# A change to a kernel

A Trainium2 kernel in raw Bass for eight cores. Each change is traced through the code before it is run; then its result is given, and at the end why.

## The inputs

From the reference program:

~~~python
D_MODEL = 1024
BATCH = 1
SEQ = 2048
DEPTH = 1
CHUNK = 64
HEAD_DIM = 64
ROPE_THETA = 10000.0
EPS = 1e-6
NEG_INF = -1e30
SWA_Q_HEADS = 8
SWA_KV_HEADS = 2
SWA_GROUP = SWA_Q_HEADS // SWA_KV_HEADS
SWA_WINDOW = 128
SWA_WINDOW_CHUNKS = SWA_WINDOW // CHUNK
SWA_Q_W = SWA_Q_HEADS * HEAD_DIM
SWA_KV_W = SWA_KV_HEADS * HEAD_DIM
SGU_GROUPS = 4
SGU_GROUP_WIDTH = 64
SGU_WIDTH = SGU_GROUPS * SGU_GROUP_WIDTH
SGU_BLOCK = 128
MEM_LEN = 256
MEM_HEADS = 4
MEM_WIDTH = MEM_HEADS * HEAD_DIM
N_BRANCHES = 3
D_FF = 4 * D_MODEL
IN_COLS = SWA_Q_W + 2 * SWA_KV_W + 2 * SGU_WIDTH + MEM_WIDTH
MIX_WIDTH = SWA_Q_W + SGU_WIDTH + MEM_WIDTH
IN_SPLITS = (SWA_Q_W, SWA_Q_W + SWA_KV_W, SWA_Q_W + 2 * SWA_KV_W,
             SWA_Q_W + 2 * SWA_KV_W + 2 * SGU_WIDTH)
kernel_name = 'hybrid_chunk_causal_gated_block'
_drawn_inputs = setup_inputs
def setup_inputs(seed: int = 0) -> dict:
    key = jax.random.key(seed)
    ks = jax.random.split(key, 24)
    f32 = jnp.float32
    nrm = lambda k, shp, scale: jax.random.normal(k, shp, f32) * scale
    gain = lambda k, shp: 1.0 + 0.02 * jax.random.normal(k, shp, f32)
    x = jax.random.normal(ks[0], (BATCH, SEQ, D_MODEL), f32)
    mem = jax.random.normal(ks[1], (BATCH, MEM_LEN, D_MODEL), f32)
    offset = jax.random.randint(ks[2], (BATCH,), 0, 65536, dtype=jnp.int32)
    positions = (offset[:, None] + jnp.arange(SEQ, dtype=jnp.int32)[None, :]).astype(jnp.int32)
    w_branch = jnp.concatenate([
        nrm(ks[13], (DEPTH, SWA_Q_W, D_MODEL), SWA_Q_W ** -0.5),
        nrm(ks[14], (DEPTH, SGU_WIDTH, D_MODEL), SGU_WIDTH ** -0.5),
        nrm(ks[15], (DEPTH, MEM_WIDTH, D_MODEL), MEM_WIDTH ** -0.5)], axis=1)
    return {
        'x': x,
        'mem': mem,
        'positions': positions,
        'attn_norm_g': gain(ks[3], (DEPTH, D_MODEL)),
        'w_in': nrm(ks[4], (DEPTH, D_MODEL, IN_COLS), D_MODEL ** -0.5),
        'swa_sinks': nrm(ks[5], (DEPTH, SWA_Q_HEADS), 1.0),
        'sgu_ln_g': gain(ks[6], (DEPTH, SGU_WIDTH)),
        'sgu_ln_b': nrm(ks[7], (DEPTH, SGU_WIDTH), 0.02),
        'sgu_w_s': nrm(ks[8], (DEPTH, SGU_GROUPS, SGU_BLOCK, SGU_BLOCK), SGU_BLOCK ** -0.5),
        'sgu_b_s': 1.0 + nrm(ks[9], (DEPTH, SGU_GROUPS, SGU_BLOCK), 0.1),
        'mem_norm_g': gain(ks[10], (DEPTH, D_MODEL)),
        'w_mem_kv': nrm(ks[11], (DEPTH, D_MODEL, 2 * MEM_WIDTH), D_MODEL ** -0.5),
        'w_gate': nrm(ks[12], (DEPTH, D_MODEL, N_BRANCHES * D_MODEL), D_MODEL ** -0.5),
        'b_gate': nrm(ks[16], (DEPTH, N_BRANCHES * D_MODEL), 0.02),
        'w_branch': w_branch,
        'w_out': nrm(ks[17], (DEPTH, D_MODEL, D_MODEL), D_MODEL ** -0.5),
        'ffn_norm_g': gain(ks[18], (DEPTH, D_MODEL)),
        'w_ff1': nrm(ks[19], (DEPTH, D_MODEL, D_FF), D_MODEL ** -0.5),
        'w_ff2': nrm(ks[20], (DEPTH, D_FF, D_MODEL), D_FF ** -0.5),
        'final_norm_g': gain(ks[21], (D_MODEL,)),
    }
def setup_inputs(seed=0):
    import zlib
    import numpy as np
    out = dict(_drawn_inputs(seed))
    spreads = {}
    factors = {'attn_norm_g': 4.737,
     'swa_sinks': 64.0,
     'sgu_ln_g': 22.508,
     'sgu_ln_b': 21.743,
     'mem_norm_g': 8.0,
     'b_gate': 8.0,
     'ffn_norm_g': 12.668,
     'final_norm_g': 7.593,
     'sgu_b_s': 3.725}
    for name, (base, spread) in spreads.items():
        noise = np.random.default_rng([zlib.crc32(name.encode()), seed]).standard_normal(out[name].shape)
        drawn = base * np.exp(spread * noise) if base else spread * noise
        out[name] = __import__('jax').numpy.asarray(drawn.astype(out[name].dtype))
    for name, factor in factors.items():
        out[name] = (out[name] * factor).astype(out[name].dtype)
    return out
~~~

## The kernel

This version passes the check below. Parts that the changes do not touch are left out, as marked.

~~~python
import concourse.bass as bass
from concourse import mybir
from contextlib import ExitStack
F32 = mybir.dt.float32
F32R = mybir.dt.float32r
I32 = mybir.dt.int32
ACT = mybir.ActivationFunctionType
ALU = mybir.AluOpType
AX = mybir.AxisListType
CORES = 8
P = 128
D = 1024
KC = D // P
SEQ = 2048
T = SEQ // CORES
CH = 64
HALO = CH
TH = HALO + T
# ... lines 19 to 26 left out
WINDOWS = (0, HALO, TH - P)
FIRST, TOGETHER = 4, 4
BLOCK = TH + TOGETHER * P
ATTEND = 0
Q_S, V_S, U_S, Z_S, QM_S = 4, 5, 6, 8, 10
PROJ, MEM_STRIPS, GATES, BRANCH, OUT, QUARTERS = 12, 4, 24, 8, 8, 4
# ... lines 33 to 35 left out
OUT0 = BRANCH0 + BRANCH
FF0 = OUT0 + OUT
STRIPS = FF0 + QUARTERS * 2 * KC
# ... lines 39 to 43 left out
C_BGATE = 32
C_SINK = 56
C_INVF, C_SIGN, C_HALFPI, C_MASK = 60, 61, 62, 63
GAINS = 64
C_BS = GAINS
C_LNG = C_BS + 2 * P
C_LNB = C_LNG + 256
C_WS = C_LNB + 256
C_ALL = C_WS + 4 * P
ST_MAX, ST_NEGM, ST_SINKEXP, ST_SUM, ST_RDEN = 0, 4, 8, 12, 16
ST_BN, ST_LN, ST_LNRSTD = 20, 32, 36
ST_MS, ST_RSTD, ST_MEM_MS, ST_MEM_RSTD, ST_Y_MS, ST_Y_RSTD = 40, 44, 48, 50, 52, 54
ST_X1_SUM, ST_R2, ST_Y_SUM = 56, 58, 60
ST_QSCALE = 48 + 16
TWO_PI_PARTS = (6.28125, 0.00193023681640625, 5.062669515609741e-06, 7.6936233e-09)
ROUND = 12582912.0
def build(nc, xw, memT, early, weights, small, gfin, yT):
    ctx = ExitStack()
    with ctx:
        def sb(name, shape, dt=F32):
            return ctx.enter_context(nc.sbuf_tensor(name, shape, dt))
        def sem(name):
            return ctx.enter_context(nc.semaphore(name))
        H = sb("H", [P, 2 * KC * TH], F32R)
# ... lines 68 to 74 stand in the diff
        XW = sb("XW", [P, GAINS + KC * BLOCK])
        mem_x = sb("mem_x", [P, KC * MEM])
        G = sb("G", [P, GATES * T])
        C = sb("C", [P, C_ALL - GAINS])
        HB = sb("HB", [P, GATES])
        EARLY = sb("EARLY", [P, TH + P], I32)
        POS, ident = EARLY[:, 0:TH], EARLY[:, TH:TH + P].bitcast(F32)
        ang, turns, COS, SIN = (sb(n, [P, TH]) for n in ("ang", "turns", "COS", "SIN"))
        x_rows, x_rstd_bc = sb("x_rows", [P, 3 * P]), sb("x_rstd_bc", [P, TH])
        mem_rows, mem_rstd_bc = sb("mem_rows", [P, MEM]), sb("mem_rstd_bc", [P, MEM])
        k_raw, k_rot, v_raw = sb("k_raw", [P, TH]), sb("k_rot", [P, TH]), sb("v_raw", [P, TH])
        z_raw, z_y, z_g = sb("z_raw", [P, 4 * T]), sb("z_y", [P, 4 * T]), sb("z_g", [P, 4 * T])
        qm = sb("qm", [P, 2 * T])
        KM, VM = sb("KM", [P, 2 * MEM]), sb("VM", [P, MT * 256])
        v_tok = sb("v_tok", [P, NCH * P])
        probsT, ff_rows = sb("probsT", [P, 1024]), sb("ff_rows", [P, 4 * T])
        st = sb("st", [P, 66])
        neg_sink = sb("neg_sink", [P, 4])
        mh, one = sb("mh", [P, 1]), sb("one", [P, 1])
        PS = ctx.enter_context(nc.psum_tensor("PS", [P, 8 * 512], F32))
        def bank(i, n=512, o=0):
            return PS[:, 512 * i + o:512 * i + o + n]
        blocks = XW[:, GAINS:GAINS + KC * BLOCK].rearrange("p (k c) -> p k c", c=BLOCK)
        col = lambda c, n=1: XW[:, c:c + n] if c < GAINS else C[:, c - GAINS:c - GAINS + n]
        f32 = lambda ap: ap.bitcast(F32)
        x_at = lambda k, t0=0: XW[:, GAINS + k * BLOCK + t0:GAINS + k * BLOCK + TH]
# ... lines 101 to 104 left out
        x_sq, mem_sq = G[:, 0:KC * TH], G[:, KC * TH:KC * TH + KC * MEM]
        term = [z_raw[:, 0:3 * T], z_y[:, 0:3 * T]]
        ln_v, mixed = q_rot[:, 0:NT, :], q_rot[:, 2:4, :]
        x1 = G[:, 0:KC * T]
        x2 = G[:, KC * T:2 * KC * T].rearrange("p (t c) -> p t c", t=NT)
        x1_tok = G[:, 2 * KC * T:3 * KC * T].rearrange("p (t c) -> p t c", t=NT)
        gain_row = mem_x[:, 0:D]
        probs = [mem_x[:, j * 1024:(j + 1) * 1024] for j in range(2)]
        low_side = [q_rot[:, j, :] for j in range(2)]
        summed = [q_raw[:, j, :] for j in range(2)]
        hid = [q_raw[:, 2 + j, :] for j in range(2)]
        warm = z_y[:, 0:T]
        scores = PS[:, 1024:2048].rearrange("p (c k) -> p c k", k=256)
        raw_loaded = [sem(f"raw_loaded{j}") for j in range(RAW_SLOTS)]
        first_loaded = [sem(f"first_loaded{k}") for k in range(KC)]
        mem_loaded = [sem(f"mem_loaded{j}") for j in range(2)]
        y_stored = [sem(f"y_stored{j}") for j in range(4)]
        gain_loaded = sem("gain_loaded")
        early_loaded, rest_loaded = (sem(n) for n in ("early_loaded", "rest_loaded"))
        names = """half_hi half_lo w_hi w_lo strip_done act_evicted dve_evicted setup hb_ready power_set warm_set
            x_hi h_ready x_squared x_sum x_stat x_ms x_rstd x_rows_ready x_spread x_rstd_ready
            mem_hi mem_ready mem_squared mem_sum mem_stat mem_ms mem_rstd mem_rows_ready mem_spread mem_rstd_ready
            angle_step angle trig rope_scaled q_scaled k_swapped k_step k_ready q_swapped q_step q_ready
            v_turned v_copied z_step z_y_ready z_tanh z_ready
# ... lines 129 to 135 stand in the diff
        def place(h):
            return 2 * (h % 2) + h // 2
        def acc(half, t):
            return bank(4 + 2 * half + t)
        ff1_strip = lambda q, j: FF0 + q * 2 * KC + j
        ff2_strip = lambda q, m: FF0 + q * 2 * KC + KC + m
        hidden = lambda q: (M_hi, M_lo) if q % 2 == 0 else (O_hi, O_lo)
        def dve_evictions(s):
            return s - V_S + 1 - (MEM0 - QM_S if s >= MEM0 else 0)
        y_part = lambda j: x2[:, j // 2, 512 * (j % 2):512 * (j % 2 + 1)]
        program = ctx.enter_context(nc.Block())
        @program.sync
        def _(sp):
            def load(s):
                if s >= FIRST + RAW_SLOTS:
                    sp.wait_ge(sig["w_lo"], s - RAW_SLOTS - FIRST + 1)
                sp.dma_start(RAW[s % RAW_SLOTS][:], weights[s - FIRST, :, :]).then_inc(raw_loaded[s % RAW_SLOTS], 16)
            half = KC * MEM // 2
            for k in range(KC):
                part = slice(GAINS + k * BLOCK if k else 0, GAINS + (k + 1) * BLOCK)
                sp.dma_start(XW[:, part], xw[:, part]).then_inc(first_loaded[k], 16)
            load(4)
            load(5)
            sp.dma_start(EARLY[:], early[:, :]).then_inc(early_loaded, 16)
            for s in range(6, 10):
                load(s)
            for j in range(2):
                part = slice(j * half, (j + 1) * half)
                sp.dma_start(mem_x[:, part], memT[:, part]).then_inc(mem_loaded[j], 16)
                load(10 + j)
            for s in range(12, FF0 + 4):
# ... lines 167 to 171 left out
            for s in range(FF0 + 4, STRIPS):
# ... lines 173 to 179 left out
        def _(pe):
            def product(s, k, out, hi, lo, start, stop, shared=False):
                w = slice(k * P, (k + 1) * P)
                wh, wl = W_hi[s % W_SLOTS][:, w], W_lo[s % W_SLOTS][:, w]
                pe.matmul(out, wh, hi, start=start, stop=False, skip_group_check=shared)
                pe.matmul(out, wh, lo, start=False, stop=False, skip_group_check=shared)
                return pe.matmul(out, wl, hi, start=False, stop=stop, skip_group_check=shared)
            def strip(s, out, src, pitch, first, width):
                pe.wait_ge(sig["w_lo"], s - HALVED + 1)
                for k in range(KC):
                    t = slice(k * pitch + first, k * pitch + first + width)
                    last = product(s, k, out, src[0][:, t], src[1][:, t], k == 0, k == KC - 1)
                last.then_inc(sig["strip_done"], 1)
# ... lines 193 to 201 left out
            def by_token(s, half, out, src, pitch, first, ready=None):
                pe.wait_ge(sig["w_lo"], s - HALVED + 1)
                for i in range(KC // 2):
                    k = half * KC // 2 + i
                    if ready:
                        pe.wait_ge(ready, k + 1)
                    w = slice(256 * i, 256 * (i + 1))
                    wh, wl = W_hi[s % W_SLOTS][:, w], W_lo[s % W_SLOTS][:, w]
                    for t in range(2):
                        tokens = slice(k * pitch + first + t * P, k * pitch + first + (t + 1) * P)
                        hi, lo = src[0][:, tokens], src[1][:, tokens]
# ... lines 213 to 216 left out
                last.then_inc(sig["strip_done"], 1)
# ... lines 218 to 223 left out
            def token_stat(src, out, starts, name):
                for j, t in enumerate(starts):
                    last = pe.matmul(out[:, j:j + 1], src[:, t:t + P], one[:], start=True, stop=True)
                last.then_inc(name, 1)
            H_both, M_both = (H_hi, H_lo), (M_hi, M_lo)
            def first_strips():
                for k in range(KC):
# ... lines 231 to 233 left out
                    for i in range(TOGETHER):
                        w = slice((k % 2 * TOGETHER + i) * P, (k % 2 * TOGETHER + i + 1) * P)
                        t = slice(k * TH + (HALO if i else 0), (k + 1) * TH)
# ... lines 237 to 240 left out
                    if k % 2:
                        last.then_inc(sig["strip_done"], 1)
            def proj(s):
                if s >= V_S:
                    bank_free(s)
                at, width = (0, TH) if s == V_S else (HALO, T)
                strip(s, bank(4 if s == Q_S else s % 2, width), H_both, TH, at, width)
# ... lines 248 to 266 left out
            for j in range(2):
                by_token(Z_S + j, j, bank(4), H_both, TH, HALO)
# ... lines 269 to 274 left out
            for j in range(2):
                by_token(MEM0 + j, j, bank(5), M_both, MEM, 0, sig["mem_ready"])
# ... lines 277 to 279 left out
            for s in range(MEM0 + 2, GATE0):
                bank_free(s)
                strip(s, bank(s % 2, MEM), M_both, MEM, 0, MEM)
            def swa_scores(n):
# ... lines 284 to 287 left out
                for c in (0, 2, 1, 3):
                    kv, pair = c // 2, c % 2
                    rows = slice(CH * kv, CH * kv + CH)
# ... lines 291 to 317 left out
            def mem_scores(t):
# ... lines 319 to 321 left out
                for h in range(4):
                    rows = slice(CH * (h % 2), CH * (h % 2) + CH)
# ... lines 324 to 342 left out
            for g in range(GATES):
# ... lines 344 to 353 left out
                for t in range(NT):
                    if g == 12 + ATTEND + 4 * t:
                        mem_scores(t)
                    if g == 15 + ATTEND + 4 * t:
                        mem_turn(t)
                    if g == 17 + ATTEND + 4 * t:
                        mem_pv(t)
                s = GATE0 + g
                bank_free(s)
                strip(s, bank(s % 2, T), H_both, TH, HALO, T)
            pe.wait_ge(sig["p_ready"], (NCH + NT))
            pe.wait_ge(sig["probsT_copied"], NCH + NT)
            for m in range(BRANCH):
                s, at = BRANCH0 + m, 1024 + 1024 * (m % 2)
                if m >= 2:
                    pe.wait_ge(sig["term_ready"], m - 1)
                pe.wait_ge(sig["w_lo"], s - HALVED + 1)
                for j, (k0, k1) in enumerate(((0, 4), (4, 6), (6, 8))):
                    if m == 0:
                        if j == 1:
                            pe.wait_ge(sig["sgu_ready"], 1)
                        else:
                            pe.wait_ge(sig["o_ready"], NCH if j == 0 else NCH + NT)
                    for k in range(k0, k1):
# ... lines 378 to 392 stand in the diff
                            pe.wait_ge(sig["w_lo"], s + j - HALVED + 1)
# ... lines 394 to 412 stand in the diff
                for j in range(KC):
# ... lines 414 to 426 stand in the diff
                for half in range(2):
                    for t in range(NT):
                        for j in range(4):
                            at = (4 * half + j) * T + t * P
                            last = turn(acc(half, t)[:, j * P:(j + 1) * P], x1[:, at:at + P])
                        last.then_inc(sig["x1_turned"], 1)
            def ff2(q):
                hi, lo = hidden(q)
                if q == 0:
                    pe.wait_ge(sig["x1_copied"], 4)
                def part(m, t):
                    s, half, pair = ff2_strip(q, m), m // 4, m % 4
                    wh, wl = W_hi[s % W_SLOTS], W_lo[s % W_SLOTS]
                    pe.wait_ge(sig["w_lo"], s - HALVED + 1)
                    for i in range(2):
                        k = 2 * pair + i
                        if half == 0 and t == 0:
                            pe.wait_ge(sig["hid_ready"], q * KC + k + 1)
                        tokens, cols = slice(k * T + t * P, k * T + (t + 1) * P), slice(512 * i, 512 * (i + 1))
                        begin, end = q == 0 and k == 0, q == QUARTERS - 1 and k == KC - 1
                        pe.matmul(acc(half, t), hi[:, tokens], wh[:, cols], start=begin, stop=False)
                        pe.matmul(acc(half, t), hi[:, tokens], wl[:, cols], start=False, stop=False)
                        last = pe.matmul(acc(half, t), lo[:, tokens], wh[:, cols], start=False, stop=end)
                    if t == 0 and q == QUARTERS - 1 and pair == 3:
                        last.then_inc(sig["first_done"], 1)
                    if t == 1:
                        last.then_inc(sig["strip_done"], 1)
# ... lines 454 to 464 left out
        def _(act):
            def split_hi(s):
# ... lines 467 to 469 left out
                act.wait_ge(sig["strip_done"], s - W_SLOTS + 1)
                act.activation(W_hi[s % W_SLOTS][:], RAW[s % RAW_SLOTS][:], ACT.Copy).then_inc(sig["w_hi"], 1)
            def mean_square(src, c, n, name):
                act.activation(st[:, c:c + n], src, ACT.Copy, scale=1.0 / D, bias=EPS).then_inc(name, 1)
            def mem_hi(k):
                t = slice(k * MEM, (k + 1) * MEM)
                if k % 4 == 0:
                    act.wait_ge(mem_loaded[k // 4], 16)
                act.activation(M_hi[:, t], mem_x[:, t], ACT.Copy, scale=col(C_GMEM + k)).then_inc(sig["mem_hi"], 1)
            def x_hi(k):
                t = slice(k * TH, (k + 1) * TH)
                act.wait_ge(first_loaded[k], 16)
                act.activation(H_hi[:, t], x_at(k), ACT.Copy, scale=col(C_GATTN + k)).then_inc(sig["x_hi"], 1)
            def half_hi(k):
                j, part = k // 2, slice(k % 2 * TOGETHER * P, (k % 2 + 1) * TOGETHER * P)
                act.activation(W_hi[j][:, part], first_w(k), ACT.Copy).then_inc(sig["half_hi"], 1)
            def evict(i):
                s = FIRST - 1 if i < TOGETHER else Q_S + i - TOGETHER
                act.wait_ge(sig["strip_done"], s + 1)
                dst = q_raw[:, i - 1, :] if i else k_raw[:]
                act.activation(dst, bank(i, T if i else TH), ACT.Copy).then_inc(sig["act_evicted"], 1)
            def evict_qm(j):
                act.wait_ge(sig["strip_done"], QM_S + j + 1)
                act.activation(qm[:, j * T:(j + 1) * T], bank((QM_S + j) % 2, T), ACT.Copy).then_inc(sig["act_evicted"], 1)
            def x_square(k):
                act.activation(x_sq[:, k * TH:(k + 1) * TH], x_at(k), ACT.Square).then_inc(sig["x_squared"], 1)
            def mem_squares(j):
                t = slice(2 * j * MEM, 2 * (j + 1) * MEM)
# ... lines 498 to 513 left out
            act.activation(HB[:], col(C_BGATE, GATES), ACT.Copy, scale=0.5).then_inc(sig["hb_ready"], 1)
# ... lines 515 to 519 left out
            act.activation(x_rstd_bc[:], bank(2, TH), ACT.Copy).then_inc(sig["x_rstd_ready"], 1)
# ... lines 521 to 532 left out
            act.activation(v_tok[:], bank(5), ACT.Copy).then_inc(sig["v_copied"], 1)
# ... lines 534 to 537 left out
            act.activation(SIN[:], ang[:], ACT.Sin, scale=col(C_SIGN)).then_inc(sig["trig"], 1)
            act.activation(turns[:], ang[:], ACT.Abs).then_inc(sig["trig"], 1)
            act.wait_ge(sig["trig"], 2)
            act.activation(COS[:], turns[:], ACT.Sin, bias=col(C_HALFPI), scale=-1.0).then_inc(sig["trig"], 1)
# ... lines 542 to 551 left out
            act.activation(mem_rstd_bc[:], bank(3, MEM), ACT.Copy).then_inc(sig["mem_rstd_ready"], 1)
# ... lines 553 to 555 left out
            def gelu_tanh():
                act.wait_ge(sig["z_y_ready"], 1)
                act.activation(z_y[:], z_y[:], ACT.Tanh, scale=GELU_S).then_inc(sig["z_tanh"], 1)
            def gate_slot(g):
                split_hi(GATE0 + g + W_SLOTS)
                act.wait_ge(sig["dve_evicted"], dve_evictions(GATE0 + g))
                act.activation(G3[:, g, :], gate_in[g % 2], ACT.Tanh, bias=HB[:, g:g + 1], scale=0.5)\
                    .then_inc(sig["gate_ready"], 1)
            def swa_exps(n):
                act.wait_ge(sig["neg_max"], n + 1)
                for c in range(4):
                    act.activation(probs[n % 2][:, c * P:(c + 1) * P], scores[:, c, 0:P], ACT.Exp, scale=SCALE,
# ... lines 568 to 572 left out
            def mem_exps(t):
                act.wait_ge(sig["neg_max"], NCH + t + 1)
                for c in range(4):
                    act.activation(probs[t % 2][:, c * MEM:(c + 1) * MEM], scores[:, c, :], ACT.Exp,
                                   scale=st[:, ST_QSCALE + t:ST_QSCALE + t + 1],
                                   bias=st[:, ST_NEGM + c:ST_NEGM + c + 1],
                                   accum_out=st[:, ST_SUM + c:ST_SUM + c + 1]).then_inc(sig["exp_done"], 1)
            def turned_copy(i, width):
                act.wait_ge(sig["turned"], i + 1)
                act.activation(probsT[:, 0:width], PS[:, 2048:2048 + width], ACT.Copy).then_inc(sig["probsT_copied"], 1)
            def head_major(tile, k0, n, t0, width):
                return tile[:].rearrange("p (k t) -> p k t", t=T)[:, k0:k0 + n, t0:t0 + width]
            def swa_o(n):
                act.wait_ge(sig["pv_done"], n + 1)
                act.activation(head_major(O_hi, 0, 4, n * CH, CH), bank(7, 256).rearrange("p (s c) -> p s c", c=CH),
                               ACT.Copy).then_inc(sig["o_hi"], 1)
            def mem_o(t):
                act.wait_ge(sig["pv_done"], NCH + t + 1)
                act.activation(head_major(O_hi, 6, 2, t * P, P), bank(7, 256).rearrange("p (s c) -> p s c", c=P),
                               ACT.Copy).then_inc(sig["o_hi"], 1)
            def sgu_o():
                act.wait_ge(sig["sgu_o"], 1)
                act.activation(O_hi[:, 4 * T:6 * T].rearrange("p (j t) -> p j t", t=T), mixed, ACT.Copy).then_inc(sig["sgu_hi"], 1)
            def square_x2(half):
                for t in range(NT):
                    i, c = 2 * half + t, ST_Y_SUM + 2 * t + half
                    act.wait_ge(sig["x2_ready"], i + 1)
                    if half == 0:
                        act.wait_ge(sig["x1_sum"], NT)
                    else:
                        act.wait_ge(sig["x2_sum"], i - 1)
                    act.activation(ff_rows[:, 512 * t:512 * (t + 1)], x2[:, t, 512 * half:512 * (half + 1)], ACT.Square,
                                   scale=1.0 / 32, accum_out=st[:, c:c + 1]).then_inc(sig["x2_sum"], 1)
            for g in range(GATES):
                if g == ATTEND:
                    swa_exps(0)
                gate_slot(g)
                for n in range(NCH):
                    if g == 3 * n + 2 + ATTEND:
                        turned_copy(n, 512)
                        swa_exps(n + 1) if n + 1 < NCH else mem_exps(0)
                    if g == 3 * n + 4 + ATTEND:
                        swa_o(n)
                if g == 3 + ATTEND:
                    gelu_tanh()
                if g == 14 + ATTEND:
                    sgu_o()
                for t in range(NT):
                    if g == 14 + ATTEND + 4 * t:
                        turned_copy(NCH + t, 1024)
                    if g == 15 + ATTEND + 4 * t and t + 1 < NT:
                        mem_exps(t + 1)
                    if g == 16 + ATTEND + 4 * t:
                        mem_o(t)
            for m in range(BRANCH):
                split_hi(BRANCH0 + m + W_SLOTS)
                if m < BRANCH - 1:
# ... lines 630 to 639 stand in the diff
            def ff1(q):
                hi = hidden(q)[0]
                for j in range(KC):
                    i = q * KC + j
                    act.wait_ge(sig["strip_done"], ff1_strip(q, j) + 1)
                    if i >= 2:
                        act.wait_ge(sig["ff1_evicted"], i - 1)
                    act.activation(low_side[i % 2], bank((i + 2) % 3, T, T), ACT.Copy).then_inc(sig["low_side"], 1)
                    split_hi(ff1_strip(q, j) + W_SLOTS)
                    act.wait_ge(sig["hid_sq"], i + 1)
                    act.activation(hi[:, j * T:(j + 1) * T], hid[i % 2], ACT.Copy).then_inc(sig["hid_hi"], 1)
                    if i in (4, 5):
                        for t in range(NT):
                            half = i - 4
                            act.wait_ge(sig["x1_turned"], 2 * half + t + 1)
                            act.activation(x1_tok[:, t, 512 * half:512 * (half + 1)], acc(half, t), ACT.Copy)\
                                .then_inc(sig["x1_copied"], 1)
                    if i in (6, 7):
                        t = i - 6
                        act.wait_ge(sig["x1_copied"], 4)
                        if t == 1:
                            act.wait_ge(sig["x1_sum"], 1)
                        act.activation(ff_rows[:], x1_tok[:, t, :], ACT.Square,
                                       accum_out=st[:, ST_X1_SUM + t:ST_X1_SUM + t + 1]).then_inc(sig["x1_sum"], 1)
# ... lines 664 to 672 left out
            act.activation(y_part(2), y_part(2), ACT.Copy, scale=st[:, ST_Y_RSTD + 1:ST_Y_RSTD + 2]).then_inc(sig["y_scaled"], 1)
# ... lines 674 to 676 left out
        def _(dve):
            def split_lo(s):
# ... lines 679 to 682 left out
                dve.tensor_tensor(lo[:], raw, f32(hi[:]), ALU.subtract).then_inc(sig["w_lo"], 1)
            def rows_of(dst, c, n, ready, name):
                dve.wait_ge(ready, 1)
                dve.tensor_copy(dst[:, 0:n * P].rearrange("p (t c) -> p t c", c=P),
                                st[:, c:c + n].unsqueeze(2).to_broadcast([P, n, P])).then_inc(name, 1)
            def mem_low(k):
                t = slice(k * MEM, (k + 1) * MEM)
                dve.wait_ge(sig["mem_hi"], k + 1)
                dve.scalar_tensor_tensor(M_lo[:, t], mem_x[:, t], col(C_GMEM + k), f32(M_hi[:, t]), ALU.mult, ALU.subtract)\
                    .then_inc(sig["mem_ready"], 1)
            def x_low(k):
                t = slice(k * TH, (k + 1) * TH)
                dve.wait_ge(sig["x_hi"], k + 1)
                dve.scalar_tensor_tensor(H_lo[:, t], x_at(k), col(C_GATTN + k), f32(H_hi[:, t]), ALU.mult, ALU.subtract)\
                    .then_inc(sig["h_ready"], 1)
            def half_lo(k):
                j, part = k // 2, slice(k % 2 * TOGETHER * P, (k % 2 + 1) * TOGETHER * P)
                dve.wait_ge(sig["half_hi"], k + 1)
                dve.tensor_tensor(W_lo[j][:, part], first_w(k), f32(W_hi[j][:, part]), ALU.subtract)\
                    .then_inc(sig["half_lo"], 1)
            def x_fold(i):
# ... lines 704 to 706 left out
                other = slice(TH, 2 * TH) if i == 3 else slice(2 * (i + 1) * TH, 2 * (i + 2) * TH)
                if i:
                    dve.wait_ge(sig["x_sum"], i)
                dve.tensor_tensor(x_sq[:, 0:n], x_sq[:, 0:n], x_sq[:, other], ALU.add).then_inc(sig["x_sum"], 1)
            def mem_fold(i):
# ... lines 712 to 715 left out
                dve.tensor_tensor(mem_sq[:, 0:n], mem_sq[:, 0:n], mem_sq[:, n:2 * n], ALU.add).then_inc(sig["mem_sum"], 1)
# ... lines 717 to 726 left out
            dve.tensor_scalar(neg_sink[:], col(C_SINK, 4), -1.0, None, ALU.mult).then_inc(sig["setup"], 1)
            def evict(s, dst, src, scale):
                dve.wait_ge(sig["strip_done"], s + 1)
                dve.tensor_tensor(dst, src, scale, ALU.mult).then_inc(sig["dve_evicted"], 1)
            own = x_rstd_bc[:, HALO:TH]
            chunked = lambda ap: ap.rearrange("p s (n c) -> p s n c", c=CH)
            over = lambda ap: ap[:, HALO:TH].unsqueeze(1).to_broadcast([P, 4, T])
            def angles(part):
                if part == 0:
                    dve.wait_ge(early_loaded, 16)
                    dve.tensor_scalar(ang[:], POS, col(C_INVF), None, ALU.mult).then_inc(sig["angle_step"], 1)
                    dve.wait_ge(sig["angle_step"], 1)
                    dve.tensor_scalar(turns[:], ang[:], 1.0 / 6.283185307179586, ROUND, ALU.mult, ALU.add)\
                        .then_inc(sig["angle_step"], 1)
                    dve.wait_ge(sig["angle_step"], 2)
                    dve.tensor_scalar(turns[:], turns[:], -ROUND, None, ALU.add).then_inc(sig["angle_step"], 1)
                for j in (2 * part, 2 * part + 1):
                    dve.wait_ge(sig["angle_step"], 3 + j)
                    dve.scalar_tensor_tensor(ang[:], turns[:], -TWO_PI_PARTS[j], ang[:], ALU.mult, ALU.add)\
# ... lines 746 to 749 left out
            def scale_angles():
                dve.wait_ge(sig["trig"], 3)
                dve.tensor_tensor(SIN[:], SIN[:], x_rstd_bc[:], ALU.mult).then_inc(sig["rope_scaled"], 1)
                dve.tensor_tensor(COS[:], COS[:], x_rstd_bc[:], ALU.mult).then_inc(sig["rope_scaled"], 1)
            def turn_keys():
                dve.wait_ge(sig["k_swapped"], 4 * 16)
                dve.wait_ge(sig["rope_scaled"], 2)
                dve.tensor_tensor(k_rot[:], k_rot[:], SIN[:], ALU.mult).then_inc(sig["k_step"], 1)
                dve.tensor_tensor(k_raw[:], k_raw[:], COS[:], ALU.mult).then_inc(sig["k_step"], 1)
                dve.wait_ge(sig["k_step"], 2)
                dve.tensor_tensor(k_rot[:], k_rot[:], k_raw[:], ALU.add).then_inc(sig["k_ready"], 1)
            def turn_queries(step):
                if step == 0:
                    dve.wait_ge(sig["q_swapped"], 4 * 16)
                    dve.wait_ge(sig["rope_scaled"], 2)
                    dve.tensor_tensor(q_rot, q_rot, over(SIN), ALU.mult).then_inc(sig["q_step"], 1)
                elif step == 1:
                    dve.tensor_tensor(q_raw, q_raw, over(COS), ALU.mult).then_inc(sig["q_step"], 1)
                else:
                    dve.wait_ge(sig["q_step"], 2)
                    dve.tensor_tensor(q_rope.rearrange("p n (s c) -> p s n c", c=CH), chunked(q_rot), chunked(q_raw), ALU.add).then_inc(sig["q_ready"], 1)
            def gelu_argument():
                dve.wait_ge(sig["dve_evicted"], QM_S - V_S)
                dve.scalar_tensor_tensor(z_y[:], z_raw[:], GELU_C, z_raw[:], ALU.mult, ALU.mult).then_inc(sig["z_step"], 1)
            def gelu_argument_rest():
                dve.wait_ge(sig["z_step"], 1)
                dve.scalar_tensor_tensor(z_y[:], z_y[:], 1.0, z_raw[:], ALU.add, ALU.mult).then_inc(sig["z_y_ready"], 1)
            def gelu_twice():
                dve.wait_ge(sig["z_tanh"], 1)
                dve.scalar_tensor_tensor(z_g[:], z_y[:], 1.0, z_raw[:], ALU.add, ALU.mult).then_inc(sig["z_ready"], 1)
# ... lines 780 to 785 left out
            def evict_tokens(s, dst, src, c):
                dve.wait_ge(sig["strip_done"], s + 2)
                for t in range(2):
                    cols = slice(256 * t, 256 * (t + 1))
                    dve.tensor_scalar(dst[:, cols], src[:, cols], st[:, c + t:c + t + 1], None, ALU.mult)\
                        .then_inc(sig["dve_evicted"], 1)
            for s in range(U_S, MEM0):
# ... lines 793 to 796 left out
                elif s == QM_S:
                    dve.tensor_scalar(st[:, ST_QSCALE:ST_QSCALE + NT], st[:, ST_RSTD + 1:ST_RSTD + 1 + NT], SCALE, None,
                                      ALU.mult).then_inc(sig["q_scaled"], 1)
# ... lines 800 to 815 left out
            for j in range(MEM_STRIPS):
                if j == 0:
                    dve.wait_ge(sig["strip_done"], MEM0 + 1)
# ... lines 819 to 834 left out
            def swa_head(n):
                dve.wait_ge(sig["scored"], n + 1)
                sc3 = scores[:, :, 0:P]
                if n == 0:
                    dve.tensor_scalar(sc3[:, :, 0:CH], sc3[:, :, 0:CH], col(C_MASK), None, ALU.add).then_inc(sig["masked"], 1)
# ... lines 840 to 843 left out
                dve.scalar_tensor_tensor(st[:, ST_NEGM:ST_NEGM + 4], st[:, ST_MAX:ST_MAX + 4], -SCALE, neg_sink[:],
                                         ALU.mult, ALU.min).then_inc(sig["neg_max"], 1)
                dve.wait_ge(sig["neg_max"], n + 1)
                dve.tensor_tensor(st[:, ST_SINKEXP:ST_SINKEXP + 4], st[:, ST_NEGM:ST_NEGM + 4], col(C_SINK, 4), ALU.add)\
                    .then_inc(sig["shifted"], 1)
            def mem_head(t):
# ... lines 850 to 854 left out
                dve.tensor_scalar(st[:, ST_NEGM:ST_NEGM + 4], st[:, ST_MAX:ST_MAX + 4], st[:, ST_QSCALE + t:ST_QSCALE + t + 1],
                                  -1.0, ALU.mult, ALU.mult).then_inc(sig["neg_max"], 1)
            def normalise(i, width):
# ... lines 858 to 860 left out
                dve.tensor_tensor(p3, p3, st[:, ST_RDEN:ST_RDEN + 4].unsqueeze(2).to_broadcast([P, 4, width]), ALU.mult)\
                    .then_inc(sig["p_ready"], 1)
            def swa_tail(n):
                dve.wait_ge(sig["exp_done"], 5 * (n + 1))
                dve.tensor_tensor(st[:, ST_SUM:ST_SUM + 4], st[:, ST_SUM:ST_SUM + 4],
                                  st[:, ST_SINKEXP:ST_SINKEXP + 4], ALU.add).then_inc(sig["den_done"], 1)
# ... lines 867 to 871 left out
            def low(k0, n, t0, width, i):
                view = lambda tile: tile[:].rearrange("p (k t) -> p k t", t=T)[:, k0:k0 + n, t0:t0 + width]
                dve.wait_ge(sig["o_hi"], i + 1)
                dve.tensor_tensor(view(O_lo), bank(7, 256).rearrange("p (s c) -> p s c", c=width), f32(view(O_hi)),
                                  ALU.subtract).then_inc(sig["o_ready"], 1)
            def layer_norm():
                dve.wait_ge(sig["z_ready"], 1)
                for t in range(NT):
                    bn, mv = slice(ST_BN + 6 * t, ST_BN + 6 * t + 6), slice(ST_LN + 2 * t, ST_LN + 2 * t + 2)
# ... lines 881 to 883 left out
            def layer_norm_rest():
                dve.wait_ge(sig["ln_rstd"], NT)
                dve.wait_ge(sig["ln_var"], NT)
                for t in range(NT):
                    v = ln_v[:, t, :]
                    dve.tensor_scalar(v, z_g[:, 256 * (NT + t):256 * (NT + t + 1)], st[:, ST_LN + 2 * t:ST_LN + 2 * t + 1],
                                      st[:, ST_LNRSTD + t:ST_LNRSTD + t + 1], ALU.subtract, ALU.mult).then_inc(sig["ln_x"], 1)
                    dve.wait_ge(sig["ln_x"], t + 1)
                    dve.tensor_tensor(v, v, col(C_LNG, 256), ALU.mult).then_inc(sig["ln_gx"], 1)
                    dve.wait_ge(sig["ln_gx"], t + 1)
                    dve.tensor_tensor(v, v, col(C_LNB, 256), ALU.add).then_inc(sig["ln_ready"], 1)
            def sgu_out():
# ... lines 896 to 898 left out
                dve.tensor_tensor(mixed.rearrange("p j (t c) -> p j t c", c=P), tiled(bank(6)), bias, ALU.add)\
                    .then_inc(sig["sgu_bias"], 1)
                dve.wait_ge(sig["sgu_bias"], 1)
                dve.scalar_tensor_tensor(mixed, mixed, 0.5, z_g[:, 0:2 * T].rearrange("p (j t) -> p j t", t=T), ALU.mult, ALU.mult)\
                    .then_inc(sig["sgu_o"], 1)
            def sgu_low():
# ... lines 905 to 907 left out
                dve.tensor_tensor(own(O_lo), mixed, f32(own(O_hi)), ALU.subtract)\
# ... lines 909 to 930 left out
                if g == 10 + ATTEND:
                    layer_norm_rest()
                if g == 14 + ATTEND:
                    sgu_out()
                if g == 15 + ATTEND:
                    sgu_low()
                for t in range(NT):
                    if g == 13 + ATTEND + 4 * t:
                        mem_tail(t)
                    if g == 15 + ATTEND + 4 * t and t + 1 < NT:
                        mem_head(t + 1)
                    if g == 16 + ATTEND + 4 * t:
                        low(6, 2, t * P, P, NCH + t)
                split_lo(GATE0 + g + LO_AHEAD)
            three = lambda ap: ap.rearrange("p (j t) -> p j t", t=T)
            def terms(m):
                at = 1024 + 1024 * (m % 2)
                dve.wait_ge(sig["strip_done"], BRANCH0 + m + 1)
                if m == 0:
                    dve.wait_ge(sig["gate_ready"], GATES)
                if m >= 2:
                    dve.wait_ge(sig["merged_ready"], m - 1)
                gates = G[:].rearrange("p (j m t) -> p j m t", m=BRANCH, t=T)[:, :, m, :]
# ... lines 954 to 962 stand in the diff
                dve.wait_ge(sig["term_ready"], m + 1)
                dve.tensor_tensor(t3[:, 0:T], t3[:, 0:T], t3[:, T:2 * T], ALU.add).then_inc(sig["last_sum"], 1)
                dve.wait_ge(sig["last_sum"], 1)
                dve.tensor_tensor(t3[:, 0:T], t3[:, 0:T], t3[:, 2 * T:3 * T], ALU.add).then_inc(sig["last_sum"], 1)
            terms(0)
            split_lo(BRANCH0 + LO_AHEAD)
            for m in range(1, BRANCH - 1):
                terms(m)
                merged_low(m - 1)
                split_lo(BRANCH0 + m + LO_AHEAD)
            terms(BRANCH - 1)
            last_sums(BRANCH - 1)
            merged_low(BRANCH - 2)
            merged_low(BRANCH - 1)
            split_lo(BRANCH0 + BRANCH - 1 + LO_AHEAD)
# ... lines 978 to 984 stand in the diff
                dve.wait_ge(sig["hf_hi"], m + 1)
                dve.scalar_tensor_tensor(F[:, m, 1, :], x1[:, t], col(C_GFFN + m), f32(F[:, m, 0, :]), ALU.mult, ALU.subtract)\
                    .then_inc(sig["hf_ready"], 1)
                if m == OUT - 1:
                    split_lo(OUT0 + m + LO_AHEAD)
            def ff1(q):
                hi, lo = hidden(q)
                for j in range(KC):
                    i, t = q * KC + j, slice(j * T, (j + 1) * T)
                    dve.wait_ge(sig["low_side"], i + 1)
                    dve.tensor_tensor(summed[i % 2], bank((i + 2) % 3, T), low_side[i % 2], ALU.add).then_inc(sig["ff1_evicted"], 1)
                    dve.wait_ge(sig["ff1_evicted"], i + 1)
                    dve.scalar_tensor_tensor(hid[i % 2], summed[i % 2], 0.0, summed[i % 2], ALU.max, ALU.mult)\
                        .then_inc(sig["hid_sq"], 1)
                    split_lo(ff1_strip(q, j) + LO_AHEAD)
                    dve.wait_ge(sig["hid_sq"], i + 1)
                    dve.wait_ge(sig["hid_hi"], i + 1)
                    dve.tensor_tensor(lo[:, t], hid[i % 2], f32(hi[:, t]), ALU.subtract).then_inc(sig["hid_ready"], 1)
            def x2_of(half, t):
                cols = slice(512 * half, 512 * (half + 1))
                if t == 0:
                    dve.wait_ge(sig["first_done"], half + 1)
                else:
                    dve.wait_ge(sig["strip_done"], ff2_strip(QUARTERS - 1, 4 * half + 3) + 1)
                dve.scalar_tensor_tensor(x2[:, t, cols], acc(half, t), st[:, ST_R2 + t:ST_R2 + t + 1], x1_tok[:, t, cols],
                                         ALU.mult, ALU.add).then_inc(sig["x2_ready"], 1)
            for q in range(QUARTERS):
                ff1(q)
                if q == 0:
                    dve.wait_ge(sig["x1_sum"], NT)
                    dve.tensor_scalar(st[:, ST_R2:ST_R2 + NT], st[:, ST_X1_SUM:ST_X1_SUM + NT], 1.0 / D, EPS, ALU.mult, ALU.add)\
                        .then_inc(sig["x1_ms"], 1)
                    dve.wait_ge(sig["x1_ms"], 1)
                    dve.reciprocal(st[:, ST_R2:ST_R2 + NT], st[:, ST_R2:ST_R2 + NT]).then_inc(sig["r2_ready"], 1)
                for m in range(KC):
                    split_lo(ff2_strip(q, m) + LO_AHEAD)
                    if q == QUARTERS - 1 and m == 4:
                        dve.wait_ge(sig["r2_ready"], 1)
# ... lines 1023 to 1025 left out
            def mean_of(t):
# ... lines 1027 to 1029 left out
                dve.tensor_tensor(st[:, c:c + 1], st[:, c:c + 1], sums[:, t, 1:2], ALU.add).then_inc(sig["x2_sums"], 1)
            def y_of(j):
                c = ST_Y_RSTD + j // 2
                dve.wait_ge(sig["y_rstd"], j // 2 + 1)
                dve.scalar_tensor_tensor(y_part(j), y_part(j), st[:, c:c + 1], gain_row[:, 512 * (j % 2):512 * (j % 2 + 1)],
                                         ALU.mult, ALU.mult).then_inc(sig["y_ready"], 1)
            dve.wait_ge(sig["x2_sum"], NT)
            dve.tensor_scalar(st[:, ST_Y_MS:ST_Y_MS + NT], sums[:, :, 0], EPS, None, ALU.add).then_inc(sig["x2_ms"], 1)
            dve.wait_ge(gain_loaded, 16)
            dve.tensor_tensor(y_part(2), y_part(2), gain_row[:, 0:512], ALU.mult).then_inc(sig["x2g_ready"], 1)
# ... lines 1040 to 1047 left out
        def _(pool):
# ... lines 1049 to 1054 left out
            def swap_halves(dst, src, name):
                for j in range(4):
                    o = 32 * (j ^ 1)
                    pool.dma_start(dst[32 * j:32 * j + 32], src[o:o + 32]).then_inc(name, 16)
# ... lines 1059 to 1066 left out
            for t in range(NT):
                c, v = ST_LNRSTD + t, ST_LN + 2 * t + 1
                pool.wait_ge(sig["ln_var"], t + 1)
                pool.tensor_scalar(st[:, c:c + 1], st[:, v:v + 1], 4.0 * EPS, None, ALU.add).then_inc(sig["ln_step"], 1)
                pool.wait_ge(sig["ln_step"], t + 1)
                power(st[:, c:c + 1], st[:, c:c + 1], 1, sig["ln_rstd"])
            for m in range(BRANCH - 1):
                t3 = term[m % 2]
                pool.wait_ge(sig["term_ready"], m + 1)
                pool.tensor_tensor(t3[:, 0:T], t3[:, 0:T], t3[:, T:2 * T], ALU.add).then_inc(sig["merged_sum"], 1)
                pool.wait_ge(sig["merged_sum"], 2 * m + 1)
                pool.tensor_tensor(t3[:, 0:T], t3[:, 0:T], t3[:, 2 * T:3 * T], ALU.add).then_inc(sig["merged_sum"], 1)
# ... lines 1079 to 1081 left out
def layout(x, mem, positions, attn_norm_g, w_in, swa_sinks, sgu_ln_g, sgu_ln_b, sgu_w_s, sgu_b_s, mem_norm_g,
# ... lines 1083 to 1113 left out
    padded = np.concatenate([np.zeros((HALO, D), x.dtype), x[0]])
    positions = np.concatenate([np.zeros((1, HALO), positions.dtype), positions], axis=1)
    unit = np.eye(P, dtype=np.float32).view(np.int32)
    maps = []
    for c in range(CORES):
# ... lines 1119 to 1128 left out
        here = slice(c * T, c * T + TH)
# ... lines 1130 to 1147 left out
~~~

## The check

Each version is built for the chip and then run in the instruction-level simulator with its race detector on. The run must end, and the outputs must be finite and agree with the reference within bounds. A version can fail by a data race, a semaphore race, a deadlock, NaN or inf, wrong values, a read of memory that it has not written, or a refusal by the build. The simulator fills memory that was never written with NaN and refuses most reads of bytes that still belong to an earlier tile. The race detector takes semaphore waits and drains, with what follows from them, as order. Queue order serves between TensorE's matmuls and transposes, except in the row-tile case below; on another engine it does not order a compute instruction's write after an earlier compute instruction's read, whatever the distance. It also counts as data races, when nothing orders them, two engines on one PSUM bank and 32-partition quadrant, reads included; two matmuls from different row tiles of one tiling mode into one bank and quadrant; and two Pool instructions in which different Q7 cores both read or both write the same 16 partitions, the cores being counted from each operand's start partition. A wait on an engine's compute instruction covers its earlier compute instructions. Most reads of SBUF or PSUM bytes last written under another tensor's name are refused, padding included.

## Change 1, to the kernel above

~~~diff
--- before.py
+++ after.py
@@ -68,7 +68,9 @@
         H_hi, H_lo = (H[:, v * KC * TH:(v + 1) * KC * TH] for v in range(2))
         F = H[:, 0:2 * KC * T].rearrange("p (k v t) -> p k v t", v=2, t=T)
         O_hi, O_lo = sb("O_hi", [P, KC * T], F32R), sb("O_lo", [P, KC * T], F32R)
-        M_hi, M_lo = sb("M_hi", [P, KC * T], F32R), sb("M_lo", [P, KC * T], F32R)
+        M = sb("M", [P, 2 * KC * T], F32R)
+        M_hi, M_lo = (M[:, v * KC * T:(v + 1) * KC * T] for v in range(2))
+        merged = M[:].rearrange("p (k v t) -> p k v t", v=2, t=T)
         RAW = [sb(f"RAW{j}", [P, D]) for j in range(RAW_SLOTS)]
         W_hi = [sb(f"W_hi{j}", [P, D], F32R) for j in range(W_SLOTS)]
         W_lo = [sb(f"W_lo{j}", [P, D], F32R) for j in range(W_SLOTS)]
@@ -129,7 +131,7 @@
             ln_stat ln_var ln_step ln_rstd ln_x ln_gx ln_ready sgu_mixed sgu_bias sgu_o sgu_hi sgu_ready
             scored masked row_max neg_max shifted exp_done den_done rden_done p_ready turned probsT_copied pv_done o_hi o_ready
             gate_ready term_ready merged_sum last_sum merged_hi merged_ready
-            x1_ready hf_hi hf_ready x1_turned x1_copied x1_sum x1_ms r2_ready
+            out_low x1_high x1_ready hf_hi hf_ready x1_turned x1_copied x1_sum x1_ms r2_ready
             low_side ff1_evicted hid_hi hid_sq hid_ready first_done x2_ready x2_sum x2_sums x2g_ready y_scaled
             x2_ms y_rstd y_ready""".split()
         sig = {n: sem(n) for n in names}
@@ -378,15 +380,12 @@
                         t = slice(k * T, (k + 1) * T)
                         last = product(s, k, PS[:, at + j * T:at + (j + 1) * T], O_hi[:, t], O_lo[:, t], k == k0, k == k1 - 1)
                 last.then_inc(sig["strip_done"], 1)
-            def in_three(s, k, out, src, start, stop):
-                t = slice(k * T, (k + 1) * T)
-                return product(s, k, out, src[0][:, t], src[1][:, t], start, stop)
             def side_by_side(s, k, out, src, start, stop):
                 w = slice(k * P, (k + 1) * P)
                 wh, wl = W_hi[s % W_SLOTS][:, w], W_lo[s % W_SLOTS][:, w]
                 pe.matmul(out, wh, src[:, k, :, :].rearrange("p v t -> p (v t)"), start=start, stop=False)
                 return pe.matmul(out[:, 0:T], wl, src[:, k, 0, :], start=False, stop=stop)
-            def strip_pair(s, outs, src, ready, late, contract):
+            def strip_pair(s, outs, src, ready, late):
                 for first, end in ((0, KC - late), (KC - late, KC)):
                     for j in range(2):
                         if first == 0:
@@ -394,19 +393,19 @@
                         for k in range(first, end):
                             if j == 0:
                                 pe.wait_ge(ready, k + 1)
-                            last = contract(s + j, k, outs[j], src, k == 0, k == KC - 1)
+                            last = side_by_side(s + j, k, outs[j], src, k == 0, k == KC - 1)
                         if end == KC:
                             last.then_inc(sig["strip_done"], 1)
-            def ff1_strip_product(s, out):
+            def strip_by_side(s, out, src):
                 pe.wait_ge(sig["w_lo"], s - HALVED + 1)
                 for k in range(KC):
-                    last = side_by_side(s, k, out, F, k == 0, k == KC - 1)
+                    last = side_by_side(s, k, out, src, k == 0, k == KC - 1)
                 last.then_inc(sig["strip_done"], 1)
             pe.wait_ge(sig["dve_evicted"], dve_evictions(GATE0 + GATES - 1))
-            strip_pair(OUT0, (bank(0, T), bank(1, T)), M_both, sig["merged_ready"], 2, in_three)
+            strip_pair(OUT0, (bank(0), bank(1)), merged, sig["merged_ready"], 2)
             for m in range(2, OUT):
                 pe.wait_ge(sig["x1_ready"], m - 1)
-                strip(OUT0 + m, bank(m % 2, T), M_both, T, 0, T)
+                strip_by_side(OUT0 + m, bank(m % 2), merged)
             def ff1_bank(i):
                 return bank((i + 2) % 3)
             def ff1(q):
@@ -414,13 +413,13 @@
                     i = q * KC + j
                     if i == 0:
                         pe.wait_ge(sig["x1_ready"], OUT - 1)
-                        strip_pair(FF0, (ff1_bank(0), ff1_bank(1)), F, sig["hf_ready"], 1, side_by_side)
+                        strip_pair(FF0, (ff1_bank(0), ff1_bank(1)), F, sig["hf_ready"], 1)
                     elif i >= 2:
                         if i == 2:
                             pe.wait_ge(sig["x1_ready"], OUT)
                         else:
                             pe.wait_ge(sig["ff1_evicted"], i - 2)
-                        ff1_strip_product(ff1_strip(q, j), ff1_bank(i))
+                        strip_by_side(ff1_strip(q, j), ff1_bank(i), F)
                     if i == 3:
                         turn_x1()
             def turn_x1():
@@ -630,10 +629,14 @@
                     act.wait_ge(sig["merged_sum"], 2 * m + 2)
                 else:
                     act.wait_ge(sig["last_sum"], 2)
-                act.activation(M_hi[:, m * T:(m + 1) * T], term[m % 2][:, 0:T], ACT.Copy, scale=0.5)\
+                act.activation(merged[:, m, 0, :], term[m % 2][:, 0:T], ACT.Copy, scale=0.5)\
                     .then_inc(sig["merged_hi"], 1)
             for m in range(OUT):
                 t = slice(m * T, (m + 1) * T)
+                act.wait_ge(sig["strip_done"], OUT0 + m + 1)
+                if m >= 2:
+                    act.wait_ge(sig["x1_ready"], m - 1)
+                act.activation(low_side[m % 2], bank(m % 2, T, T), ACT.Copy).then_inc(sig["out_low"], 1)
                 act.wait_ge(sig["x1_ready"], m + 1)
                 act.activation(F[:, m, 0, :], x1[:, t], ACT.Copy, scale=col(C_GFFN + m)).then_inc(sig["hf_hi"], 1)
                 split_hi(OUT0 + m + W_SLOTS)
@@ -954,9 +957,8 @@
                 dve.scalar_tensor_tensor(three(term[m % 2]), gates, 1.0, three(PS[:, at:at + 3 * T]), ALU.add, ALU.mult)\
                     .then_inc(sig["term_ready"], 1)
             def merged_low(m):
-                t = slice(m * T, (m + 1) * T)
                 dve.wait_ge(sig["merged_hi"], m + 1)
-                dve.scalar_tensor_tensor(M_lo[:, t], term[m % 2][:, 0:T], 0.5, f32(M_hi[:, t]), ALU.mult, ALU.subtract)\
+                dve.scalar_tensor_tensor(merged[:, m, 1, :], term[m % 2][:, 0:T], 0.5, f32(merged[:, m, 0, :]), ALU.mult, ALU.subtract)\
                     .then_inc(sig["merged_ready"], 1)
             def last_sums(m):
                 t3 = term[m % 2]
@@ -978,7 +980,10 @@
             for m in range(OUT):
                 t = slice(m * T, (m + 1) * T)
                 dve.wait_ge(sig["strip_done"], OUT0 + m + 1)
-                dve.tensor_tensor(x1[:, t], bank(m % 2, T), x_at(m, HALO), ALU.add).then_inc(sig["x1_ready"], 1)
+                dve.tensor_tensor(x1[:, t], bank(m % 2, T), x_at(m, HALO), ALU.add).then_inc(sig["x1_high"], 1)
+                dve.wait_ge(sig["x1_high"], m + 1)
+                dve.wait_ge(sig["out_low"], m + 1)
+                dve.tensor_tensor(x1[:, t], x1[:, t], low_side[m % 2], ALU.add).then_inc(sig["x1_ready"], 1)
                 dve.wait_ge(sig["x1_ready"], m + 1)
                 if m < OUT - 1:
                     split_lo(OUT0 + m + LO_AHEAD)
~~~

### Trace

1. The diff, hunk by hunk.
- Tiles: `M_hi`, `M_lo` become halves of one F32R tile `M` of `2 * KC * T` = 4096 columns; `merged` is a (k, v, t) view of it.
- Semaphores: `out_low` and `x1_high` are added.
- PE helpers: `in_three` goes, `strip_pair` loses `contract`, and `ff1_strip_product` becomes `strip_by_side` with a source.
- PE output strips: `strip_pair` and `strip_by_side` now write 512 columns of banks 0 and 1 from `merged`.
- PE `ff1`: the call names change only.
- ACT: the merged high part goes to `merged[:, m, 0, :]`; each OUT strip gains a copy of `bank(m % 2, T, T)` into `low_side[m % 2]`, with waits.
- DVE: `merged_low` writes `merged[:, m, 1, :]`; each `x1` eviction becomes two adds, with `x1_high` and `out_low`.

2. Tile sizes. T = 256, so `M` takes 4096 × 4 = 16384 bytes per partition, the same as the two 8192-byte tiles before. `M_hi` is columns 0..2047 and `M_lo` is 2048..4095. The printed uses, `M_hi[:, t]`, `src[0][:, tokens]` and `hi[:, j * T:(j + 1) * T]`, slice two dimensions and work on an access pattern. Space is unchanged.

3. Does `merged` overwrite live data? For m = 0 it covers columns 0..511, and for m = 4 columns 2048..2559, which is old `M_lo`. The last readers of the memory halves are the PE strips MEM0..MEM0+3, which precede all gate strips. ACT writes merged after `merged_sum`, which follows `term_ready` and `strip_done` of BRANCH0. That is later than the memory strips in PE order, so the write follows the reads. The `M_lo` writes by DVE preceded those PE reads through `mem_ready`. Closed.

4. Who writes `merged` before PE reads it? ACT writes v = 0 and increments `merged_hi`. DVE waits `merged_hi >= m + 1`, writes v = 1 and increments `merged_ready`. PE waits `merged_ready >= k + 1` in `strip_pair` for j = 0. At k = 0 it needs 1, and at k = 7 it needs 8. DVE issues the lows in order 0..7. Strips m = 2..7 follow on PE after the wait for 8. Closed.

5. The contraction. `side_by_side` puts wh·hi in columns 0..255 and wh·lo in 256..511 by one matmul of N = 512, one 2 KiB bank. Then wl·hi is added to columns 0..255. At k = 0 `start=True` clears the bank's bits and writes all 512 columns, so the second matmul adds. The sum of the halves is wh·hi + wl·hi + wh·lo, the same three products as before. The stop flag stands on the last wl product only, and columns 256..511 are last written one matmul earlier. The `ff1` strips use the same two instructions, and the Trainium skill's PSUM page states that `last_mm` has no observable effect. The values are right.

6. Can PE reuse a bank too early? For m = 2 PE waits `x1_ready >= 1` and writes bank 0. `x1_ready` for strip 0 comes from the second DVE add, which waited `x1_high >= 1` and `out_low >= 1`, so both readers of bank 0 are finished. For m = 7 the wait is for 6, which is strip 5, the earlier user of bank 1. Closed. In `ff1`, i = 0 goes to bank 2, and i = 1 to bank 0 after `x1_ready >= 7` (strip 6). i = 2 goes to bank 1 after 8 (strip 7). Closed.

7. `low_side[m % 2]` is `q_rot[:, m % 2, :]`. For m = 2 ACT waits `x1_ready >= 1`, so DVE has read slot 0. For m = 7 it waits for 6, strip 5 in slot 1. Its earlier contents, `ln_v`, served the SGU products, complete before the branch strips. The first `ff1` low copy comes after ACT waited `x1_ready >= 8`. Closed.

8. Is there a cycle? For m = 0 ACT waits `strip_done` OUT0+1, copies, increments `out_low` to 1, then waits `x1_ready >= 1`. DVE waits the same strip, adds, waits `x1_high >= 1` and `out_low >= 1`, and adds. Neither waits on something behind itself. PE's strip 2 needs `x1_ready` 1, already on the way. In `m = 7` ACT gives `out_low` 8 before its wait for `x1_ready` 8. `split_hi(OUT0 + m + W_SLOTS)` keeps its place after these. There is no deadlock.

9. Do the two engines meet on one PSUM bank? ACT has `act.wait_ge(sig["strip_done"], OUT0 + m + 1)`, then reads `bank(m % 2, T, T)`: for m = 0, bank 0 columns 256..511, all 128 partitions. DVE has `dve.wait_ge(sig["strip_done"], OUT0 + m + 1)`, then reads `bank(m % 2, T)`: bank 0 columns 0..255, all 128 partitions. Is there an edge between them? The DVE wait on `out_low` stands after its PSUM read, ahead of the second add, which reads `x1` and `low_side` only. ACT never waits on `x1_high`. ACT's next wait, `x1_ready >= 1`, stands after its own read. Thus both reads are released by the same increment with nothing between them.

10. Trips m = 2 and m = 7. For m = 2 ACT additionally waits `x1_ready >= 1`, which orders it behind DVE's strip 0 and not behind the DVE read of strip 2. DVE's preceding waits, such as `hf_hi >= 2`, order it behind ACT's work for strip 1, before the ACT copy of strip 2. For m = 7 the same holds with 6 and `hf_hi >= 7`. So every trip leaves the pair open.

11. Compare `ff1`: there DVE waits `low_side >= i + 1` before `bank((i + 2) % 3, T)`, so ACT's read of the bank is complete first. The new OUT loop has its counterpart wait after the read. The Trainium skill's PSUM page says any two engines on one bank and 32-partition quadrant collide, ScalarE read with VectorE read included and disjoint columns included.

12. Remaining places. `x1` is rewritten in place by DVE after `x1_high >= m + 1`, so its own read-after-write is ordered. Each DVE add has at most one PSUM input: the first takes the bank and `x_at`, the second two SBUF inputs, both starting at partition 0. `out_low`, `x1_high` and `x1_ready` each have one incrementing engine. Nothing here fails.

13. Weighing. Values, counts and progress hold. The one fault is the unordered ACT and DVE pair of reads of `bank(m % 2)`, first met at OUT strip 0 and present on every strip, since the pair lacks an order whatever the timing. The check counts reads on one bank and quadrant as a data race. The forecast is a report of a PSUM bank conflict between the ACT low-side copy and the first DVE add.

Verdict before the run: it fails with a data race (chance of passing: 4 in 100).

### Result

The version failed with a data race.

~~~text
PsumBankConflict: PSUM bank conflict (core 0): Activation READ(PS) and the earlier DVE READ(PS) both use PSUM bank 0, partitions 0-31, and nothing orders them: the earlier instruction is DVE instruction #206 and engine Activation is only synchronized with DVE instructions through #204.
Prior Instruction I-4178 : DVE TensorTensor wait:S[strip_done]>=49 out=[dt.float32@G_set:[[6144, 128], [1, 256]]] in=[dt.float32@PS_set:[[4096, 128], [1, 256]], dt.float32@XW_set+128:[[6720, 128], [1, 256]]] op=AluOpType.add  update:S[x1_high]++1
Current Instruction I-3302 : ACT Activation wait:S[strip_done]>=49 out=[dt.float32@XW_set+640:[[6720, 128], [1, 256]]] in=[dt.float32@PS_set+256:[[4096, 128], [1, 256]], 0, 1, 0] func=ActivationFunctionType.Copy  update:S[out_low]++1
~~~

## Trying a fix

Step 9 found this fault. DVE #206 (I-4178, `x1_high`) and ACT I-3302 (`out_low`) both wait `strip_done` >= 49, OUT strip 0, and read bank 0; ACT is synchronized only through DVE #204. The `out_low` wait belongs before DVE's bank read, on all eight strips.

~~~diff
--- before.py
+++ after.py
@@ -981,7 +981,7 @@
                 t = slice(m * T, (m + 1) * T)
                 dve.wait_ge(sig["strip_done"], OUT0 + m + 1)
+                dve.wait_ge(sig["out_low"], m + 1)
                 dve.tensor_tensor(x1[:, t], bank(m % 2, T), x_at(m, HALO), ALU.add).then_inc(sig["x1_high"], 1)
                 dve.wait_ge(sig["x1_high"], m + 1)
-                dve.wait_ge(sig["out_low"], m + 1)
                 dve.tensor_tensor(x1[:, t], x1[:, t], low_side[m % 2], ALU.add).then_inc(sig["x1_ready"], 1)
                 dve.wait_ge(sig["x1_ready"], m + 1)
~~~

ACT's read of the bank completes before `out_low` lets DVE read it, and PE reuses the bank only after `x1_ready`, which follows both reads. No count or space changes. ACT raises `out_low` for strip m before it waits for that strip's `x1_ready`, so no cycle arises. What remains is a second fault that the bank conflict hid, in `merged` or in left-out lines; the recount finds none. Chance of passing: 92 in 100.

The patched version passed the check.

The run confirms that the `out_low` wait ahead of DVE's bank read ends the conflict, and that no second fault shows in the simulator; it was not run on a chip. The patch cures the fault and keeps the `merged` layout. It gives up the overlap of the two reads of one strip. DVE's `strip_done` wait is now implied by `out_low` and could go. By the printed code, an ACT wait for `x1_high >= m + 1` before its copy into `low_side` would order the pair the other way round; that version was not run.

## Why change 1 failed

The deciding rule is in the check and the Trainium skill's PSUM page: two engines on one bank and quadrant conflict unless something orders them, reads and disjoint columns included. Before the change each OUT strip was T columns wide and DVE alone read it, so no second reader had to be ordered.

A chip can be harmed: the skill page measured ScalarE read against VectorE read as raising `PSUM_COLLISION`, with wrong data read. This kernel on a chip: not run.

The trace in hindsight. The forecast was right. Step 9 decided it, by placing DVE's `out_low` wait after its PSUM read; step 11 added the contrast with `ff1`, where `low_side` is awaited first. Both hold. The patched version's passing run keeps the `merged` layout and the side-by-side product, which supports steps 2 to 5 in the simulator. Step 3's order for the memory strips, step 7's claim about `ln_v` readers and the whole of `split_hi`'s waits in step 8 rest partly on left-out lines.

To carry over. When a PSUM bank's eviction is split between ScalarE and VectorE, check that one engine's wait on the other stands before its own PSUM read, even where the two read disjoint columns.
